# A change to a kernel

A Trainium2 kernel in raw Bass. Each change is traced through the code before it is run; then its result is given, and at the end why.

## The inputs

From the reference program:

~~~python
D_MODEL = 1024
BATCH = 1
SEQ = 512
DEPTH = 1
DEC_BATCH = 8
DEC_SEQ = 4
PAST_LEN = 1024
PAGE_SIZE = 128
HEAD_DIM = 64
N_HEADS = 8
KV_HEADS = 2
HPG = N_HEADS // KV_HEADS
ATTN_WIDTH = N_HEADS * HEAD_DIM
KV_WIDTH = KV_HEADS * HEAD_DIM
ROT_DIM = HEAD_DIM // 4
ROT_HALF = ROT_DIM // 2
ROPE_THETA = 500000.0
CMP_BLOCK = 32
CMP_STRIDE = 16
CMP_HIDDEN = 128
SEL_BLOCK = 64
TOP_N = 16
N_INIT_BLOCKS = 1
N_LOCAL_BLOCKS = 2
WINDOW = 512
QBLK = 128
GMLP_GROUPS = 4
CHUNK = 128
GMLP_GROUP_WIDTH = 128
GMLP_WIDTH = GMLP_GROUPS * GMLP_GROUP_WIDTH
N_BRANCH = 2
IN_WIDTH = ATTN_WIDTH + 6 * KV_WIDTH + 3 * N_HEADS + ATTN_WIDTH + 3 * GMLP_WIDTH + N_BRANCH * D_MODEL
NEG = -1e30
BIG = 1e30
EPS = 1e-6
kernel_name = 'nsa_gmlp_gated_hybrid_step'
~~~

The reference program's inputs, by name, type and shape:

~~~text
x_prompt: float32 [1, 512, 1024]
x_sample: float32 [8, 4, 1024]
cache_k_cmp: float32 [1, 80, 128, 2, 64]
cache_v_cmp: float32 [1, 80, 128, 2, 64]
cache_k_sel: float32 [1, 80, 128, 2, 64]
cache_v_sel: float32 [1, 80, 128, 2, 64]
cache_k_win: float32 [1, 8, 512, 2, 64]
cache_v_win: float32 [1, 8, 512, 2, 64]
page_table: int32 [8, 8]
norm_g: float32 [1, 1024]
w_in: float32 [1, 1024, 5400]
cmp_k_w1: float32 [1, 2048, 128]
cmp_k_b1: float32 [1, 128]
cmp_k_w2: float32 [1, 128, 64]
cmp_k_b2: float32 [1, 64]
cmp_v_w1: float32 [1, 2048, 128]
cmp_v_b1: float32 [1, 128]
cmp_v_w2: float32 [1, 128, 64]
cmp_v_b2: float32 [1, 64]
v_norm_g: float32 [1, 512]
v_norm_b: float32 [1, 512]
w_spatial: float32 [1, 4, 128, 128]
b_spatial: float32 [1, 4, 128]
w_pa: float32 [1, 512, 1024]
w_pb: float32 [1, 512, 1024]
w_o: float32 [1, 1024, 1024]
final_g: float32 [1024]
~~~

## The kernel

This version passes the check below. Parts that the changes do not touch are left out, as marked.

~~~python
from contextlib import ExitStack
import numpy as np
import concourse.bass as bass
from concourse import mybir
F32 = mybir.dt.float32
F32R = mybir.dt.float32r
I32 = mybir.dt.int32
U32 = mybir.dt.uint32
ALU = mybir.AluOpType
ACT = mybir.ActivationFunctionType
AX = mybir.AxisListType.X
P = 128
D = 1024
KD = D // P
TP, NB, TQ = 512, 8, 4
TS = NB * TQ
T = TP + TS
NT = TP // P
HALF = T // 2
G, J, H, DH = 2, 4, 8, 64
PAST, PAGE = 1024, 128
NCS = (PAST + TQ - 32) // 16 + 1
NCP = (TP - 32) // 16 + 1
NSEL = PAST // 64 + 1
QB = 4
NQ = NB // QB
NEG = -1e30
EPS = 1e-6
SCALE = DH ** -0.5
ROT = 16
# ... lines 31 to 42 left out
NRAW = 3
# ... lines 44 to 50 left out
NC_CONST = _layout([("ident", 128), ("causal", 512), ("cos_tok", 5 * ROT), ("sin_tok", 5 * ROT), ("cos_blk", NCS),
# ... lines 52 to 54 left out
def constants():
# ... lines 56 to 81 left out
    tok = np.arange(TS)
# ... lines 83 to 90 left out
    cs, ss = np.arange(NCS)[:, None] * 16, np.arange(NSEL)[None] * 64
# ... lines 92 to 104 left out
N_PARAM = _params([("norm_g", D), ("v_g", 512), ("v_b", 512), ("b_sp", 512), ("w2k", DH), ("w2kr", DH), ("w2v", DH),
                   ("b1k", 1), ("b1v", 1), ("b2k", 1), ("b2kr", 1), ("b2v", P)])
def plan():
    order, groups = [], []
    for s, (name, kind, _, _) in enumerate(SLOTS):
# ... lines 110 to 113 left out
    state = {"n": 0}
    def main(count):
        for _ in range(count):
            if state["n"] >= len(groups):
                return
            g = groups[state["n"]]
            order.append(g)
            state["n"] += 1
            first = next(n for n, x in enumerate(groups) if x[1] == g[1])
# ... lines 123 to 132 stand in the diff
    main(3)
    order += [("kT", 0)]
    main(2)
    order += [("rope", 1), ("gates",)]
    main(3)
    order += [("kT", 1), ("kTs",), ("wbd",)]
    main(3)
# ... lines 140 to 157 stand in the diff
            order += [("qkT", b)]
            main(1)
            order += [("qkS", b)]
# ... lines 161 to 192 stand in the diff
    pending = None
    for n in range(4):
        for d in range(4):
            for hf in range(2):
                order.append(("main", "wp", n, d, hf))
                if pending:
                    order.append(pending)
                    pending = None
                if n % 2:
                    pending = ("mlo", n // 2 * 4 + d, hf)
# ... lines 203 to 217 left out
ORDER, UNITS = plan()
# ... lines 219 to 224 left out
def t_uses(s):
    kind = s[0]
    if kind == "hT":
        return ["dve", "dve"]
    if kind in ("wsT", "wbd", "kT", "kTs", "qTs", "gr", "sp", "s_turn", "s_imp", "s_out", "cs"):
# ... lines 230 to 234 left out
    if kind == "qkT":
        return ["act", "dve", "act"]
    if kind == "s_pv":
# ... lines 238 to 244 stand in the diff
for _s in ORDER:
    T_AT[_s] = len(T_USE)
    T_USE += t_uses(_s)
RING = 3
LOADS = [(w, b) for w in ("kc", "vc") for b in list(range(NB)) + ["p"]] + \
        [(w, b) for b in range(NB) for w in ("ks", "kw")]
# ... lines 251 to 268 stand in the diff
    return max(n for n, x in enumerate(MAIN) if x[1] == sl) + 1
def hid_count(c):
    return [0, 2, 4, 5, 7, 9, 10][c]
# ... lines 272 to 274 left out
def nsa_gmlp_layer(nc, x_p, x_s, ck_cmp, cv_cmp, ck_sel, cv_sel, ck_win, cv_win, pages, w_in, w1k, w1v, w_sp,
# ... lines 276 to 279 left out
    with ctx:
        def sb(name, shape, dt=F32):
            return ctx.enter_context(nc.sbuf_tensor(name, shape, dt))
        def sem(name):
            return ctx.enter_context(nc.semaphore(name))
# ... lines 285 to 287 left out
        v_tok = sb("v_tok", [P, 2, NT + 1, P])
# ... lines 289 to 291 left out
        za = sb("za", [P, 4, T])
        cst = sb("cst", [P, NC_CONST])
        prm = sb("prm", [P, N_PARAM])
# ... lines 295 to 297 left out
        vc = sb("vc", [NCS, NB, P])
        kcp = sb("kcp", [P, G, NCP])
        vcp = sb("vcp", [NCP, P])
# ... lines 301 to 306 left out
        st = sb("st", [P, 128])
# ... lines 308 to 311 left out
        rows_sb = sb("rows_sb", [P, NB], U32)
        U = sb("U", [P, 13824])
        def cs(name, rows=P):
            return cst[0:rows, CONSTS[name][0]:CONSTS[name][1]]
        def pm(name, rows=P):
            return prm[0:rows, PARAMS[name][0]:PARAMS[name][1]]
        ident = cs("ident")
        penalty = penalty_sb[:, :]
        x_in = U[:, 0:5120].rearrange("p (i c) -> p i c", i=5)
        junk = U[:, 5120:6144]
        kq = U[:, 0:5120].rearrange("p (i c) -> p i c", i=5)
        vg = U[:, 5120:7680].rearrange("p (i c) -> p i c", i=5)
# ... lines 324 to 330 stand in the diff
        t1, t2 = U[:, 7680:7680 + 252], U[:, 7936:7936 + 252]
        rt = U[:, 13312:13824]
        vs = U[:, 0:4096].rearrange("p (b s d) -> p b s d", b=QB, s=8)
# ... lines 334 to 338 left out
        ps = U[:, 11264:12928]
        SEL, WIN, CMP = 0, 1056, 1600
        pb = U[:, 0:4096].rearrange("p (b j k) -> p b j k", b=2, j=J)
        ptb = U[:, 4096:6144].rearrange("p (r n) -> p r n", r=NPT)
# ... lines 343 to 345 left out
            n = 3 + 8 * b + d
            return sig[:, n if n < 16 else n - 16, :]
        wp = U[:, 0:4096].rearrange("p (r k c) -> p r k c", r=2, k=4)
# ... lines 349 to 355 stand in the diff
        v_loaded, wp_loaded = sem("v_loaded"), [sem("wp_loaded0"), sem("wp_loaded1")]
        xr_loaded, out_done, cmp_out = sem("xr_loaded"), sem("out_done"), sem("cmp_out")
        win_out, y_out = sem("win_out"), sem("y_out")
        rows_ready, ws_masked, rope_step = sem("rows_ready"), sem("ws_masked"), sem("rope_step")
        pads_zero, st_ready, mix_fn, pv_part, pt_used = (sem("pads_zero"), sem("st_ready"), sem("mix_fn"), sem("pv_part"),
                                                         sem("pt_used"))
        ssq_ready, root_in, root_done, h_ready = sem("ssq_ready"), sem("root_in"), sem("root_done"), sem("h_ready")
        hi_done, lo_done = sem("hi_done"), sem("lo_done")
        hT_hi, hT_lo = sem("hT_hi"), sem("hT_lo")
        main_done, main_act, main_dve = sem("main_done"), sem("main_act"), sem("main_dve")
        t_done, t_act, t_dve = sem("t_done"), sem("t_act"), sem("t_dve")
        gl_tanh, gate_ready = sem("gl_tanh"), sem("gate_ready")
# ... lines 368 to 374 stand in the diff
        s_bias, s_cexp, s_cp, s_pj, s_bias2, s_exp, s_p = (sem("s_bias"), sem("s_cexp"), sem("s_cp"), sem("s_pj"),
                                                           sem("s_bias2"), sem("s_exp"), sem("s_p"))
        o_done, o_row_ready, o_free = sem("o_done"), sem("o_row_ready"), sem("o_free")
        c_in, c_exp, c_p = sem("c_in"), sem("c_exp"), sem("c_p")
        p_scored, p_bias, p_masked, p_exp, p_scaled = (sem("p_scored"), sem("p_bias"), sem("p_masked"), sem("p_exp"),
                                                       sem("p_scaled"))
        mix_ready = sem("mix_ready")
        m_sum, m_hi, m_lo = sem("m_sum"), sem("m_hi"), sem("m_lo")
        f_ssq, f_ms, f_root, f_out = sem("f_ssq"), sem("f_ms"), sem("f_root"), sem("f_out")
        dve_step, act_step = sem("dve_step"), sem("act_step")
# ... lines 385 to 395 left out
        def wait_evacuated(eng, t):
            e = T_USE[t]
            eng.wait_ge(t_act if e == "act" else t_dve, count(T_USE, t + 1, e))
# ... lines 399 to 408 left out
        def tok(i):
            return slice(i * P, (i + 1) * P) if i < NT else slice(TP, T)
        def n_sp(i):
            return P if i < NT else TS
        def split_parts(sl, hf, r, w):
            ks = slice(4 * hf, 4 * hf + 4)
            hi, lo, x = w_hi[:, sl % 2, ks, 0:w], w_lo[:, sl % 2, ks, 0:w], raw[:, r, :, 0:w]
            if not SLOTS[sl][0].startswith("ZA"):
                return [(hi, lo, x)]
# ... lines 418 to 423 stand in the diff
        wo_dram = w_o.rearrange("(k p) n -> p k n", p=P)
        block = ctx.enter_context(nc.Block())
        @block.sync
        def _(sp):
            def load_raw(r):
                s, hf = divmod(r, 2)
                if s >= len(SLOTS):
                    return
                name, kind, c0, w = SLOTS[s]
                if r >= NRAW:
                    sp.wait_ge(lo_done, r - NRAW + 1)
                dst = raw[:, r % NRAW, :, 0:w]
                ks = slice(4 * hf, 4 * hf + 4)
                if name.startswith("ZA"):
                    n = int(name[2])
                    for g in range(G):
                        a = c0 + g * 256 + n * 128
                        sp.dma_start(raw[:, r % NRAW, :, g * 128:g * 128 + 128],
                                     w_dram[:, ks, a:a + 128]).then_inc(raw_loaded[r % NRAW], 16)
                elif kind == "wo":
# ... lines 444 to 456 stand in the diff
            n_win = 0
# ... lines 458 to 464 stand in the diff
                    sp.dma_start(w1_at[1], w1v.rearrange("(j p) n -> p j n", p=P)).then_inc(w1_loaded[1], 16)
                elif s[0] == "xt" and s[2] == 0 and s[1] % 3 < 2:
                    for b in range(2 * n_win, 2 * n_win + 2):
                        sp.dma_start(sk_win[b, 0:512 - TQ, :], ck_win[b, TQ:512, :]).then_inc(win_out, 16)
                        sp.dma_start(sv_win[b, 0:512 - TQ, :], cv_win[b, TQ:512, :]).then_inc(win_out, 16)
# ... lines 470 to 504 left out
        def _(pool):
# ... lines 506 to 537 left out
                pool.dma_start(dst_p.rearrange("(i p) c -> p i c", p=P), src_p).then_inc(done, 16)
                pool.dma_start(dst_s, src_s).then_inc(out_done, 16)
# ... lines 540 to 549 stand in the diff
                    pool.dma_start(ring[0:64, n % RING, :], src.rearrange("(m r) c -> m (r c)", r=8)).then_inc(done, 16)
                elif w == "kw":
                    pool.dma_start(ring[:, n % RING, 0:512], ck_win[b].rearrange("(m r) c -> m (r c)", r=4)).then_inc(done, 16)
                else:
                    src = {"kc": ck_cmp, "vc": cv_cmp, "ks": ck_sel}[w]
                    pool.indirect_dma_start(slot, None, src, bass.IndirectOffsetOnAxis(rows_sb[:, b:b + 1], 0)).then_inc(done, 16)
            loaded = [0]
            def load_upto(n):
                while loaded[0] < min(n, len(LOADS)):
                    load(loaded[0])
                    loaded[0] += 1
            new_rows = lambda d: d[:, 512 - TQ:512, :]
            for s in ORDER:
# ... lines 563 to 568 left out
                elif s[0] == "rope":
                    if s[1] < 2:
# ... lines 571 to 576 left out
                        else:
                            store(pk_win, new_rows(sk_win), kq[:, 0:NT, c0:c0 + 128], kq[0:TS, NT, c0:c0 + 128], out_done)
                            store(pv_win, new_rows(sv_win), v_tok[:, 1, 0:NT, :], v_tok[0:TS, 1, NT, :], out_done)
# ... lines 580 to 633 stand in the diff
                    act.wait_ge(raw_loaded[r % NRAW], raw_count(r))
                    if sl >= 2:
                        act.wait_ge(main_done, slot_used(sl - 2))
# ... lines 637 to 646 left out
                elif kind == "main" and s[1] != "wp":
# ... lines 648 to 653 left out
                    if mk == "tm":
                        i = s[2]
                        r = n_sp(i)
                        src = m[0:P, :] if i < NT else m[96:128, :]
# ... lines 658 to 687 left out
                elif kind == "gates":
                    wait_main_read(act, last_of("C0"))
                    nc.scalar.activation(gate[:, 0:NT, :], gate[:, 0:NT, :], ACT.Tanh, scale=0.5)
                    nc.scalar.activation(gate[0:TS, NT, :], gate[0:TS, NT, :], ACT.Tanh, scale=0.5).then_inc(gl_tanh, 1)
                elif kind == "qT":
# ... lines 693 to 712 stand in the diff
                    if c:
                        act.wait_ge(kc_done, c)
                    else:
                        act.wait_ge(rope_step, ROPE_STEPS[2])
                    if c % 3 < 2:
                        for g in range(G):
                            act.wait_ge(hid_sum, hid_count(c) + g + 1)
                            nc.scalar.activation(hid[:, g, :], S[g][:, 0:252], ACT.Gelu_apprx_tanh, bias=b1).then_inc(hid_ready, 1)
# ... lines 721 to 732 left out
                elif kind == "s_max":
                    q = s[1]
                    act.wait_ge(s_bias, q + 1)
                    nc.scalar.activation(ps[:, CMP:CMP + NCS], O[:, 0:NCS], ACT.Exp, bias=st[:, 31:32], scale=SCALE,
                                         accum_out=st[:, 32:33]).then_inc(s_cexp, 1)
                elif kind == "s_exp":
                    q = s[1]
                    act.wait_ge(s_bias2, q + 1)
                    nc.scalar.activation(ps[:, 0:1056], ps[:, 0:1056], ACT.Exp, bias=st[:, 46:47], scale=SCALE,
                                         accum_out=st[:, 48:49])
                    nc.scalar.activation(ps[:, WIN:WIN + 512], S[2][:, :], ACT.Exp, bias=st[:, 47:48], scale=SCALE,
                                         accum_out=st[:, 49:50])
                    nc.scalar.activation(ps[:, WIN + 512:WIN + 544], ps[:, WIN + 512:WIN + 544], ACT.Exp, bias=st[:, 47:48],
                                         scale=SCALE, accum_out=st[:, 50:51]).then_inc(s_exp, 1)
                elif kind == "s_pv":
                    for k in (1, 3):
                        act.wait_ge(t_done, t + k + 1)
                        dst = ptr[1]
                        if k == 3:
                            act.wait_ge(pv_part, 2 * s[1] + 1)
                        nc.scalar.copy(dst, TB[(t + k) % 2][:, :]).then_inc(t_act, 1)
# ... lines 754 to 756 left out
                elif kind in ("ct", "pt") and T_AT[s] < len(T_USE) and t_uses(s) == ["act"]:
                    act.wait_ge(t_done, t + 1)
                    r = PT_AT[s]
                    if r >= NPT:
# ... lines 761 to 767 stand in the diff
                    m = 80 + 20 * (u % 2)
                    for j in range(J):
                        ins = nc.scalar.activation(pb[:, u % 2, j, 0:n], pb[:, u % 2, j, 0:n], ACT.Exp, bias=st[:, m + 4 + j:m + 5 + j],
                                                   scale=SCALE, accum_out=st[:, m + 8 + j:m + 9 + j])
                    ins.then_inc(p_exp, 1)
                elif kind == "main" and s[1] == "wp" and s[2] % 2:
# ... lines 774 to 777 left out
                    nc.scalar.copy(h_hi[:, n // 2 * 4 + d, c], sig_at(0, n // 2 * 4 + d)[:, c]).then_inc(m_hi, 1)
                elif kind == "fin":
                    i = s[1]
                    k = [4, 0, 1, 2, 3].index(i)
                    r = slice(0, P) if i < NT else slice(96, 128)
# ... lines 783 to 789 stand in the diff
            steps = [0]
            def seq(ins):
# ... lines 792 to 813 stand in the diff
                    dve.wait_ge(hi_done, r + 1)
                    for hi, lo, x in split_parts(sl, hf, r % NRAW, w):
# ... lines 816 to 857 left out
                elif kind == "gr":
# ... lines 859 to 863 left out
                    v.tensor_reduce(gate_row[:, :, :], tmp[:, 0, 0:48].rearrange("p (q r h) -> p q r h", q=NQ, r=3), AX, ALU.add)\
                        .then_inc(t_dve, 1)
                elif kind == "ln":
                    for i in range(NT + 1):
# ... lines 868 to 870 left out
                        seq(v.bn_stats(st[0:r, 100:106], vg[0:r, i, :]))
                        seq(v.bn_aggr(st[0:r, 106:108], st[0:r, 100:106]))
# ... lines 873 to 880 stand in the diff
                        seq(v.tensor_scalar(x, x, st[0:r, 15 + i:16 + i], st[0:r, 25 + i:26 + i], ALU.subtract, ALU.mult))
                        seq(v.tensor_tensor(x, x, pm("v_g", r), ALU.mult))
                        v.tensor_tensor(x, x, pm("v_b", r), ALU.add).then_inc(vn_ready, 1)
                elif kind == "sp":
                    i = s[1]
                    dve.wait_ge(t_done, t + 1)
                    if i < NT:
                        v.tensor_tensor(sg[:, :, tok(i)], TB[t % 2][:, :].rearrange("p (g n) -> p g n", g=4),
                                        pm("b_sp").rearrange("p (g n) -> p g n", g=4), ALU.add).then_inc(t_dve, 1)
# ... lines 890 to 895 left out
                elif kind == "main" and s[1] != "wp" and SLOTS[s[1]][0][0] in "UZ":
# ... lines 897 to 906 left out
                    else:
# ... lines 908 to 911 left out
                        else:
                            v.scalar_tensor_tensor(f, f, 1.0, M[n % 2][:, 0:HALF], ALU.add, ALU.mult).then_inc(main_dve, 1)
                            wait_main_read(dve, s)
                            v.scalar_tensor_tensor(sg[:, tile, c], sg[:, tile, c], 0.5, f, ALU.mult, ALU.mult).then_inc(mix_fn, 1)
                elif kind == "xt" and T_USE[t] == "dve":
                    c, n = s[1], s[2]
                    dve.wait_ge(t_done, t + 1)
                    if n == 0 and c:
                        dve.wait_ge(hid_sum, hid_count(c))
# ... lines 921 to 932 stand in the diff
                    if c < 3:
                        nb, nn = (QB, NCS) if c < 2 else (1, NCP)
# ... lines 935 to 938 left out
                        if c < 2:
                            v.tensor_tensor(kcT[:, QB * c:QB * c + QB, :], t1.rearrange("p (b n) -> p b n", b=QB),
                                            t2.rearrange("p (b n) -> p b n", b=QB), ALU.add).then_inc(kc_ready, 1)
# ... lines 942 to 1007 left out
                elif kind == "s_pv":
                    q = s[1]
                    dve.wait_ge(t_done, t + 1)
                    tb = TB[t % 2]
# ... lines 1012 to 1054 left out
                elif kind in ("ct", "pt") and t_uses(s) == ["dve"]:
# ... lines 1056 to 1059 left out
                    rows = NCP if kind == "ct" else P
# ... lines 1061 to 1113 left out
                elif kind == "main" and SLOTS[s[1]][1] == "wo":
# ... lines 1115 to 1120 left out
                    v.scalar_tensor_tensor(x, M[n % 2][r, 0:256], 0.5, x, ALU.mult, ALU.add).then_inc(main_dve, 1)
                elif kind == "fin":
                    i = s[1]
                    k = [4, 0, 1, 2, 3].index(i)
                    r = slice(0, P) if i < NT else slice(96, 128)
# ... lines 1126 to 1132 stand in the diff
        def _(pe):
            mm = nc.tensor.matmul
            def passes(out, lhs, rhs, n):
# ... lines 1136 to 1139 left out
            for s in ORDER:
                kind = s[0]
                t = T_AT[s]
                tb = TB[t % 2]
                if kind in ("xt",) or t_uses(s):
                    wait_t_bank(pe, t)
                if kind == "hT":
                    i = s[1]
# ... lines 1148 to 1154 stand in the diff
                        for k in range(4):
                            kk = 4 * hf + k
                            ins = pe.transpose(TB[(t + hf) % 2][:, k * n:(k + 1) * n], x_in[0:n, i, kk * P:(kk + 1) * P], ident[0:n, 0:n])
                        ins.then_inc(t_done, 1)
                elif kind == "wsT":
                    pe.wait_ge(ws_masked, 1)
                    for g in range(4):
                        ins = pe.transpose(tb[:, g * P:(g + 1) * P], ws_raw[:, g, :], ident)
# ... lines 1163 to 1168 stand in the diff
                    pe.wait_ge(rope_step, ROPE_STEPS[s[1]])
                    for i in range(NT):
# ... lines 1171 to 1176 left out
                elif kind in ("qT", "qTs"):
# ... lines 1178 to 1180 left out
                    for j in range(J):
                        src = kq[0:n, i, 512 + j * P:512 + (j + 1) * P]
# ... lines 1183 to 1189 left out
                elif kind == "main":
# ... lines 1191 to 1206 left out
                    sl = s[1]
                    name, mk, _, w = SLOTS[sl]
                    pe.wait_ge(lo_done, 2 * sl + 2)
# ... lines 1210 to 1217 stand in the diff
                        ins = passes(out[:, 0:w], lambda a, k: hx[a][:, k, c], lambda b, k: wx[b][:, sl % 2, k, 0:w], KD)
                    else:
                        a_, hf = s[2], s[3]
# ... lines 1221 to 1223 left out
                elif kind == "sp":
# ... lines 1225 to 1227 left out
                    if i == NT:
                        wait_evacuated(pe, T_AT[("wbd",)])
                    for g in range(4):
                        w = wsT[:, g, :] if i < NT else w_bd[:, g, :]
                        ins = mm(tb[:, g * n:(g + 1) * n], vg[0:n, i, g * P:(g + 1) * P], w, start=True, stop=True)
                    ins.then_inc(t_done, 1)
# ... lines 1234 to 1248 stand in the diff
                    w, cc = part(c)
                    w1 = w1_at[c // 3]
                    pe.wait_ge(w1_loaded[c // 3], 16)
                    for k in range(8 if cc < 2 else 1):
                        if k >= (6 if cc < 2 else 0):
                            wait_evacuated(pe, T_AT[("xt", c, k)])
# ... lines 1255 to 1287 left out
                elif kind == "qkT":
                    b = s[1]
                    for k in range(3):
                        ld = LOAD_AT[("ks" if k < 2 else "kw", b)]
# ... lines 1292 to 1325 left out
                elif kind == "s_pv":
# ... lines 1327 to 1345 left out
                    for k in range(1, 4):
# ... lines 1347 to 1349 left out
                        src = (None, ptr[1], ptr[0], ptr[1])[k]
# ... lines 1351 to 1356 left out
                elif kind == "s_out":
                    pe.wait_ge(o_row_ready, s[1] + 1)
                    pe.transpose(tb[:, 0:P], o_row[:, :], ident).then_inc(t_done, 1)
                elif kind == "cs":
                    i = s[1]
                    if i == 0:
                        wait_evacuated(pe, T_AT[("qT", NT - 1)])
                        wait_evacuated(pe, T_AT[("kT", 1)])
                    for j in range(J):
                        ins = mm(tb[:, j * 2 * NCP:(j + 1) * 2 * NCP].rearrange("p (g n) -> p g n", g=G), qT[:, j, tok(i)], kcp[:, :, :], start=True, stop=True)
                    ins.then_inc(t_done, 1)
# ... lines 1368 to 1381 stand in the diff
                    i, g, y = UNITS[u]
                    n = (i + 1) * P
                    for j in range(J):
# ... lines 1385 to 1387 left out
                        if k == 0:
                            pe.wait_ge(s_exp, NQ)
                        mm(S[k % 3][:, 0:n], qT[:, j, tok(i)], k_pad[:, y, g, 0:n], start=True, stop=True).then_inc(p_scored, 1)
# ... lines 1391 to 1408 stand in the diff
def kernel(x_prompt, x_sample, cache_k_cmp, cache_v_cmp, cache_k_sel, cache_v_sel, cache_k_win, cache_v_win, page_table,
           norm_g, w_in, cmp_k_w1, cmp_k_b1, cmp_k_w2, cmp_k_b2, cmp_v_w1, cmp_v_b1, cmp_v_w2, cmp_v_b2,
           v_norm_g, v_norm_b, w_spatial, b_spatial, w_pa, w_pb, w_o, final_g):
# ... lines 1412 to 1414 left out
    def rows(a, n=P):
# ... lines 1416 to 1420 left out
    params = np.zeros((P, N_PARAM), np.float32)
# ... lines 1422 to 1438 left out
    for name, a in given:
        a = np.ascontiguousarray(a)
        arrays["in_" + name] = a
        args.append(nc.dram_tensor("in_" + name, a.shape, mybir.dt.from_np(a.dtype), kind="ExternalInput").ap())
# ... lines 1443 to 1452 left out
~~~

## The check

Each version is built for the chip and then run in the instruction-level simulator with its race detector on. The run must end, and the outputs must be finite and agree with the reference within bounds. A version can fail by a data race, a semaphore race, a deadlock, NaN or inf, wrong values, a read of memory that it has not written, or a refusal by the build. The simulator fills memory that was never written with NaN and refuses most reads of bytes that still belong to an earlier tile.

## Change 1, to the kernel above

~~~diff
--- before.py
+++ after.py
@@ -123,10 +123,15 @@
             at = state["n"] - 1 - first
             if g[1] >= 1 and at < 2:
                 order.append(("split", g[1] + 1, at))
-    order += [("norm",), ("split", 0, 0), ("split", 0, 1)]
-    order += [("hT", i) for i in range(NT + 1)]
-    order += [("split", 1, 0), ("split", 1, 1)]
-    main(5)
+    order += [("norm", 0), ("split", 0, 0), ("hT", 0), ("split", 0, 1), ("norm", 1)]
+    for i in range(NT + 1):
+        main(1)
+        if i < NT:
+            order += [("hT", i + 1)]
+        if i + 2 <= NT:
+            order += [("norm", i + 2)]
+        if i < 2:
+            order += [("split", 1, i)]
     order += [("out_cmp",), ("wsT",)]
     main(5)
     order += [("rope", 0)]
@@ -140,18 +145,24 @@
     order += [("gr",)]
     main(4)
     order += [("rope", 2)]
-    main(4)
+    main(3)
     order += [("qT", i) for i in range(NT)] + [("qTs",)]
-    main(6)
     for c in range(6):
-        if c == 0:
-            order += [("xt", c, n) for n in range(8)] + [("ln",), ("hid", c)]
-            order += [("sp", i) for i in range(NT + 1)]
-        else:
-            order += [("xt", c, n) for n in range(8 if c % 3 < 2 else 1)] + [("kc", c - 1)]
+        for n in range(8 if c % 3 < 2 else 1):
+            order += [("xt", c, n)]
+            if n % 2:
+                if c == 1 and n == 7:
+                    order += [("sp", i) for i in range(NT + 1)] + [("load_w1v",)]
+                main(0 if n == 1 and c % 3 == 0 else 1)
+                if c == 1 and n == 1:
+                    order += [("ln",)]
+                if c == 1 and n == 3:
+                    order += [("lnr",), ("ln2",)]
+            if c and n == (1 if c % 3 < 2 else 0):
+                order += [("kc", c - 1)]
+        if c % 3 == 2:
             main(1)
-            order += [("hid", c)]
-    main(1)
+        order += [("hid", c)]
     order += [("kc", 5)]
     for q in range(NQ):
         for b in range(QB * q, QB * q + QB):
@@ -161,32 +172,54 @@
         order += [("s_max", q)]
         main(1)
         order += [("s_turn", q)]
-        main(1 if q == 0 else 0)
+        main(1)
         order += [("s_imp", q)]
-        main(2 - q)
+        main(1)
         order += [("s_exp", q)]
-        main(2 - q)
+        main(1 - q)
         order += [("s_scale", q)]
-        main(1 - q)
         order += [("s_pv", q), ("s_out", q)]
-    assert state["n"] == 59
+    assert state["n"] <= 59
+    main(59 - state["n"])
     units = [(i, g, y) for i in range(NT) for g in range(G) for y in range(2)]
     limit = 35 + 8 + 16 + 16 + 10
+    pending = []
+    def products(keep):
+        while len(pending) > keep:
+            order.append(pending.pop(0))
+    def turn_unit(u):
+        for kt in range(units[u][0] + 1):
+            order.append(("pt", u, kt))
+            pending.append(("pp", u, kt))
+            products(2)
+    order += [("cs", 0)]
     for u, (i, g, y) in enumerate(units):
-        if g == 0 and y == 0:
-            order += [("cs", i)]
+        n = u % 4
         order += [("ps", u)]
+        if u:
+            order += [("pn", u - 1)]
+        else:
+            main(1)
+            order += [("cn", 0)]
         main(min(1, limit - state["n"]))
+        if n == 1:
+            order += [("cv", i, 0), ("cv", i, 1)]
         if u:
-            order += [("pt", u - 1, kt) for kt in range(units[u - 1][0] + 2)]
-        if g == 0 and y == 0:
+            turn_unit(u - 1)
+        if n == 0:
+            order += [("ct", i, 0), ("ct", i, 1)]
+        order += [("px", u)]
+        if n == 0:
+            products(0)
             order += [("oz", i - 1)] if i else []
-            order += [("cn", i)]
-        order += [("pn", u)]
-        main(min(1, limit - state["n"]))
-        if g == 0 and y == 0:
-            order += [("ct", i, 0), ("ct", i, 1)]
-    order += [("pt", len(units) - 1, kt) for kt in range(NT + 1)]
+        if n == 1 and i < NT - 1:
+            order += [("cs", i + 1)]
+        if n == 3 and i < NT - 1:
+            order += [("cn", i + 1)]
+    order += [("pn", len(units) - 1)]
+    main(min(1, limit - state["n"]))
+    turn_unit(len(units) - 1)
+    products(0)
     order += [("oz", NT - 1)]
     main(len(groups))
     order += [("load_wp", 0), ("load_wp", 1)]
@@ -238,7 +271,7 @@
         return ["dve", "act", "dve", "act"]
     if kind == "ct":
         return ["act" if s[2] else "dve"]
-    if kind == "pt" and s[2] <= UNITS[s[1]][0]:
+    if kind == "pt":
         return ["act" if (s[1] + s[2]) % 2 else "dve"]
     return []
 T_USE, T_AT = [], {}
@@ -251,18 +284,17 @@
 LOAD_AT = {x: n for n, x in enumerate(LOADS)}
 PT_AT = {}
 for _s in ORDER:
-    if _s[0] == "ct" or (_s[0] == "pt" and _s[2] <= UNITS[_s[1]][0]):
+    if _s[0] in ("ct", "pt"):
         PT_AT[_s] = len(PT_AT)
 NPT = 4
 def part(c):
     return ("kc" if c < 3 else "vc"), c % 3
-def packed_used(n):
-    w, b = LOADS[n]
+def load_freed(n):
+    w, b = LOADS[n - RING]
+    if w in ("ks", "kw"):
+        return T_AT[("qkT", b)] + (2 if w == "ks" else 3)
     c = (0 if w == "kc" else 3) + (2 if b == "p" else b // QB)
     return T_AT[("xt", c, 0 if b == "p" else 2 * (b % QB) + 1)] + 1
-def load_freed(n):
-    w, b = LOADS[n - RING]
-    return T_AT[("qkT", b)] + (2 if w == "ks" else 3)
 def raw_count(r):
     return sum(32 if SLOTS[n // 2][0].startswith("ZA") else 16 for n in range(r % NRAW, r + 1, NRAW))
 def slot_used(sl):
@@ -324,7 +356,6 @@
         ws_raw = U[:, 7680:8192].rearrange("p (g s) -> p g s", g=4)
         ring = U[:, 8192:11264].rearrange("p (r c) -> p r c", r=RING)
         w1_at = [U[:, 11264:13312].rearrange("p (j n) -> p j n", j=16), U[:, 4096:6144].rearrange("p (j n) -> p j n", j=16)]
-        packed = za[:, :, :].rearrange("p j t -> p (j t)")[:, 0:2048].rearrange("p (r c) -> p r c", r=2)
         xt = U[:, 0:4096].rearrange("p (q g m) -> p q g m", q=4, g=G)
         xtp = U[:, 0:512].rearrange("p (q g m) -> p q g m", q=4, g=G)
         hid = U[:, 13312:13312 + 504].rearrange("p (g n) -> p g n", g=G)
@@ -349,7 +380,9 @@
         xr = U[:, 0:5120].rearrange("p (i c) -> p i c", i=5)
         bank = [ctx.enter_context(nc.psum_tensor(n, [P, 512], F32)) for n in ("m0", "m1", "t0", "t1", "s0", "s1", "s2", "o")]
         M, TB, S, O = bank[0:2], bank[2:4], bank[4:7], bank[7]
-        x_loaded, const_loaded, small_loaded = sem("x_loaded"), sem("const_loaded"), sem("small_loaded")
+        x_loaded = [sem(f"x_loaded{n}") for n in range(NT + 1)]
+        norm_g_loaded, ident_loaded, const_loaded, small_loaded = (sem("norm_g_loaded"), sem("ident_loaded"),
+                                                                   sem("const_loaded"), sem("small_loaded"))
         raw_loaded = [sem(f"raw_loaded{n}") for n in range(NRAW)]
         w1_loaded = [sem("w1k_loaded"), sem("w1v_loaded")]
         ring_loaded = [sem(f"ring_loaded{n}") for n in range(RING)]
@@ -368,7 +401,6 @@
         var_ready, std_ready, vn_ready = sem("var_ready"), sem("std_ready"), sem("vn_ready")
         wsT_ready, kT_ready, new_ready, qbd_ready = sem("wsT_ready"), sem("kT_ready"), sem("new_ready"), sem("qbd_ready")
         wbd_ready = sem("wbd_ready")
-        repacked = sem("repacked")
         hid_sum, hid_ready, kc_done, kc_ready = sem("hid_sum"), sem("hid_ready"), sem("kc_done"), sem("kc_ready")
         act_fn = sem("act_fn")
         qk_done = sem("qk_done")
@@ -418,6 +450,13 @@
             xs = x.rearrange("p k (g j d) -> p k g j d", g=G, j=2)
             return [(*(a[:, :, j * P:(j + 1) * P].rearrange("p k (g d) -> p k g d", g=G) for a in (hi, lo)), xs[:, :, :, j, :])
                     for j in range(2)]
+        def xt_parts(c, n, tb):
+            if c % 3 == 2:
+                return [(xtp[64 * r:64 * r + 64, :, g, :], tb[64 * g:64 * g + 64, 256 * r:256 * r + 256].rearrange("p (q m) -> p q m", q=4))
+                        for r in range(2) for g in range(G)]
+            b, r = divmod(n, 2)
+            return [(xt[64 * r:64 * r + 64, :, g, b * P:(b + 1) * P], tb[64 * g:64 * g + 64, :].rearrange("p (q m) -> p q m", q=4))
+                    for g in range(G)]
         def last_of(name):
             return ("main", SLOT[name], NT, 0)
         w_dram = w_in.rearrange("(k p) n -> p k n", p=P)
@@ -444,13 +483,20 @@
                     sp.dma_start(dst, wo_dram[:, ks, c0:c0 + w]).then_inc(raw_loaded[r % NRAW], 16)
                 else:
                     sp.dma_start(dst, w_dram[:, ks, c0:c0 + w]).then_inc(raw_loaded[r % NRAW], 16)
-            for i in range(NT):
-                sp.dma_start(x_in[:, i, :], x_p[tok(i), :]).then_inc(x_loaded, 16)
-            sp.dma_start(x_in[0:TS, NT, :], x_s).then_inc(x_loaded, 16)
-            sp.dma_start(prm[:, 0:N_PARAM], params).then_inc(const_loaded, 16)
-            sp.dma_start(cst[:, :], consts).then_inc(const_loaded, 16)
-            for r in range(NRAW):
-                load_raw(r)
+            def load_x(i):
+                sp.dma_start(x_in[0:n_sp(i), i, :], x_p[tok(i), :] if i < NT else x_s).then_inc(x_loaded[i], 16)
+            load_x(0)
+            sp.dma_start(pm("norm_g"), params[:, 0:D]).then_inc(norm_g_loaded, 16)
+            sp.dma_start(ident, consts[:, 0:P]).then_inc(ident_loaded, 16)
+            load_raw(0)
+            load_raw(1)
+            load_x(1)
+            load_x(2)
+            load_raw(2)
+            load_x(3)
+            load_x(4)
+            sp.dma_start(prm[:, D:N_PARAM], params[:, D:N_PARAM]).then_inc(const_loaded, 16)
+            sp.dma_start(cst[:, P:NC_CONST], consts[:, P:NC_CONST]).then_inc(const_loaded, 16)
             sp.dma_start(pages_sb[:, :], pages).then_inc(small_loaded, 16)
             sp.dma_start(ws_raw, w_sp).then_inc(small_loaded, 16)
             sp.dma_start(w1_at[0], w1k.rearrange("(j p) n -> p j n", p=P)).then_inc(w1_loaded[0], 16)
@@ -458,7 +504,7 @@
             for s in ORDER:
                 if s[0] == "split":
                     load_raw(2 * s[1] + s[2] + NRAW)
-                elif s == ("hid", 0):
+                elif s == ("load_w1v",):
                     sp.wait_ge(vn_ready, NT + 1)
                     sp.wait_ge(t_done, T_AT[("sp", NT)] + 1)
                     sp.wait_ge(out_done, 16 * N_OUT)
@@ -540,10 +586,9 @@
             def load(n):
                 w, b = LOADS[n]
                 if n >= RING:
-                    if LOADS[n - RING][0] in ("kc", "vc"):
-                        pool.wait_ge(repacked, n - RING + 1)
-                    else:
-                        pool.wait_ge(t_done, load_freed(n))
+                    pool.wait_ge(t_done, load_freed(n))
+                if (w, b) == ("kc", "p"):
+                    pool.wait_ge(cmp_out, 32)
                 slot, done = ring[:, n % RING, :], ring_loaded[n % RING]
                 if b == "p":
                     src = pk_cmp if w == "kc" else pv_cmp
@@ -580,54 +625,40 @@
                     else:
                         wait_main_read(pool, last_of("A1"))
                         rope_all(512, H)
-                elif s == ("ln",):
+                elif s == ("ln2",):
                     pool.wait_ge(vn_ready, NT + 1)
                     pool.dma_start(s_chunk, vg[0:TS, NT, :]).then_inc(out_done, 16)
                 elif s[0] == "xt" and s[2] % 2 == 0:
                     w, c = part(s[1])
-                    n = LOAD_AT[(w, "p" if c == 2 else c * QB + s[2] // 2)]
-                    if n == 0:
-                        pool.wait_ge(cmp_out, 32)
-                    rows = P if c < 2 else 64
-                    pool.wait_ge(ring_loaded[n % RING], 16 * (n // RING + 1))
-                    if n >= 2:
-                        pool.wait_ge(t_done, packed_used(n - 2))
-                    for g in range(G):
-                        ins = pool.tensor_copy(packed[0:rows, n % 2, :].rearrange("p (q g r d) -> p q g r d", q=4, g=G, r=2)[:, :, g],
-                                               ring[0:rows, n % RING, :].rearrange("p (q r g d) -> p q r g d", q=4, r=2, g=G)[:, :, :, g, :])
-                    ins.then_inc(repacked, 1)
-                    load_upto(n + RING + 1)
+                    load_upto(LOAD_AT[(w, "p" if c == 2 else c * QB + s[2] // 2)] + RING + 1)
                 elif s[0] == "qkT":
                     b = s[1]
-                    if b % QB == 0:
-                        if b == 0:
-                            pool.wait_ge(hid_sum, 10)
-                            pool.wait_ge(kc_done, 6)
-                            pool.wait_ge(kc_ready, 6)
-                        else:
-                            pool.wait_ge(o_done, b // QB)
-                        for n in range(QB):
-                            pool.indirect_dma_start(U[:, n * 1024:n * 1024 + 1024], None, cv_sel,
-                                                    bass.IndirectOffsetOnAxis(rows_sb[:, b + n:b + n + 1], 0)).then_inc(v_loaded, 16)
-                            pool.dma_start(U[:, 4096 + n * 512:4608 + n * 512],
-                                           cv_win[b + n].rearrange("(m r) c -> m (r c)", r=4)).then_inc(v_loaded, 16)
                     load_upto(LOAD_AT[("ks", b)] + RING + 1)
+                    if b == 0:
+                        pool.wait_ge(hid_sum, 10)
+                        pool.wait_ge(kc_done, 6)
+                        pool.wait_ge(kc_ready, 6)
+                    elif b == QB:
+                        pool.wait_ge(o_done, 1)
+                    n = b % QB
+                    pool.indirect_dma_start(U[:, n * 1024:n * 1024 + 1024], None, cv_sel,
+                                            bass.IndirectOffsetOnAxis(rows_sb[:, b:b + 1], 0)).then_inc(v_loaded, 16)
+                    pool.dma_start(U[:, 4096 + n * 512:4608 + n * 512], cv_win[b].rearrange("(m r) c -> m (r c)", r=4)).then_inc(v_loaded, 16)
         @block.scalar
         def _(act):
             for s in ORDER:
                 kind = s[0]
                 t = T_AT[s]
                 if kind == "norm":
-                    act.wait_ge(x_loaded, 16 * 5)
-                    act.wait_ge(st_ready, 1)
-                    for i in range(NT + 1):
-                        r = n_sp(i)
-                        if i:
-                            act.wait_ge(ssq_ready, i)
-                        nc.scalar.activation(junk[0:r, :], x_in[0:r, i, :], ACT.Square,
-                                             accum_out=st[0:r, i:i + 1]).then_inc(ssq_ready, 1)
-                    act.wait_ge(root_in, 1)
-                    nc.scalar.activation(st[:, 5:10], st[:, 5:10], ACT.Sqrt).then_inc(root_done, 1)
+                    i = s[1]
+                    r = n_sp(i)
+                    act.wait_ge(x_loaded[i], 16)
+                    if i:
+                        act.wait_ge(ssq_ready, i)
+                    nc.scalar.activation(junk[0:r, :], x_in[0:r, i, :], ACT.Square,
+                                         accum_out=st[0:r, i:i + 1]).then_inc(ssq_ready, 1)
+                    act.wait_ge(root_in, i + 1)
+                    nc.scalar.activation(st[0:r, 10 + i:11 + i], st[0:r, 5 + i:6 + i], ACT.Sqrt).then_inc(root_done, 1)
                 elif kind == "split":
                     _, sl, hf = s
                     r, w = 2 * sl + hf, SLOTS[sl][3]
@@ -693,20 +724,20 @@
                     i = s[1]
                     act.wait_ge(t_done, t + 1)
                     nc.scalar.copy(qT[:, :, tok(i)], TB[t % 2][:, :].rearrange("p (j n) -> p j n", j=J)).then_inc(t_act, 1)
-                elif kind == "ln":
+                elif kind == "lnr":
                     act.wait_ge(var_ready, 1)
-                    nc.scalar.activation(st[:, 20:25], st[:, 20:25], ACT.Sqrt).then_inc(std_ready, 1)
+                    nc.scalar.activation(st[:, 25:30], st[:, 20:25], ACT.Sqrt).then_inc(std_ready, 1)
                 elif kind == "xt" and T_USE[t] == "act":
                     c, n = s[1], s[2]
                     act.wait_ge(t_done, t + 1)
-                    b, g = divmod(n, 2)
                     if n == 1 and c:
                         act.wait_ge(hid_sum, hid_count(c))
                     if n == 1 and c == 0:
                         act.wait_ge(out_done, 16 * (N_OUT - 1))
                         act.wait_ge(cmp_out, 32)
-                    nc.scalar.copy(xt[:, :, g, b * P:(b + 1) * P],
-                                   TB[t % 2][:, :].rearrange("p (q m) -> p q m", q=4)).then_inc(t_act, 1)
+                    for dst, src in xt_parts(c, n, TB[t % 2]):
+                        ins = nc.scalar.copy(dst, src)
+                    ins.then_inc(t_act, 1)
                 elif kind == "hid":
                     c = s[1]
                     b1 = pm("b1k" if c < 3 else "b1v")
@@ -761,7 +792,7 @@
                         act.wait_ge(pt_used, r - NPT + 1)
                     rows = NCP if kind == "ct" else P
                     nc.scalar.copy(ptb[0:rows, r % NPT, :], TB[t % 2][0:rows, :]).then_inc(t_act, 1)
-                elif kind == "ps":
+                elif kind == "px":
                     u = s[1]
                     n = (UNITS[u][0] + 1) * P
                     act.wait_ge(p_bias, u + 1)
@@ -783,7 +814,7 @@
                     wait_main_read(act, ("main", SLOT["WO3"], i, 0))
                     nc.scalar.activation(U[r, 5120:6144], xr[r, i, :], ACT.Square, accum_out=st[r, i:i + 1]).then_inc(f_ssq, 1)
                     act.wait_ge(f_ms, k + 1)
-                    nc.scalar.activation(st[r, 5 + i:6 + i], st[r, 5 + i:6 + i], ACT.Sqrt).then_inc(f_root, 1)
+                    nc.scalar.activation(st[r, 10 + i:11 + i], st[r, 5 + i:6 + i], ACT.Sqrt).then_inc(f_root, 1)
         @block.vector
         def _(dve):
             v = nc.vector
@@ -792,22 +823,31 @@
                 steps[0] += 1
                 ins.then_inc(dve_step, 1)
                 dve.wait_ge(dve_step, steps[0])
+            def inverse_root(root, x, a):
+                seq(v.reciprocal(root, root))
+                seq(v.tensor_tensor(a, root, root, ALU.mult))
+                seq(v.tensor_tensor(a, a, x, ALU.mult))
+                seq(v.tensor_scalar(a, a, -0.5, 1.5, ALU.mult, ALU.add))
+                seq(v.tensor_tensor(root, root, a, ALU.mult))
             for s in ORDER:
                 kind = s[0]
                 t = T_AT[s]
                 if kind == "norm":
-                    v.memset(st[:, 0:30], 1.0).then_inc(st_ready, 1)
+                    i = s[1]
+                    r = n_sp(i)
+                    if i == 0:
+                        seq(v.memset(st[:, 0:30], 1.0))
+                        dve.wait_ge(norm_g_loaded, 16)
+                    dve.wait_ge(ssq_ready, i + 1)
+                    v.tensor_scalar(st[0:r, 5 + i:6 + i], st[0:r, i:i + 1], 1.0 / D, EPS, ALU.mult, ALU.add).then_inc(root_in, 1)
+                    dve.wait_ge(root_done, i + 1)
+                    inverse_root(st[0:r, 10 + i:11 + i], st[0:r, 5 + i:6 + i], st[0:r, 120:121])
+                    v.scalar_tensor_tensor(x_in[0:r, i, :], x_in[0:r, i, :], st[0:r, 10 + i:11 + i], pm("norm_g", r),
+                                           ALU.mult, ALU.mult).then_inc(h_ready, 1)
+                elif kind == "out_cmp":
                     dve.wait_ge(small_loaded, 32)
                     dve.wait_ge(const_loaded, 32)
                     v.tensor_scalar(rows_sb[:, :], pages_sb[:, :], 16.0, cs("group_mod"), ALU.mult, ALU.add).then_inc(rows_ready, 1)
-                    dve.wait_ge(ssq_ready, NT + 1)
-                    v.tensor_scalar(st[:, 5:10], st[:, 0:5], 1.0 / D, EPS, ALU.mult, ALU.add).then_inc(root_in, 1)
-                    dve.wait_ge(root_done, 1)
-                    seq(v.reciprocal(st[:, 10:15], st[:, 5:10]))
-                    for i in range(NT + 1):
-                        r = n_sp(i)
-                        v.scalar_tensor_tensor(x_in[0:r, i, :], x_in[0:r, i, :], st[0:r, 10 + i:11 + i], pm("norm_g", r),
-                                               ALU.mult, ALU.mult).then_inc(h_ready, 1)
                 elif kind == "split":
                     _, sl, hf = s
                     r, w = 2 * sl + hf, SLOTS[sl][3]
@@ -873,8 +913,9 @@
                         seq(v.tensor_copy(st[0:r, 15 + i:16 + i], st[0:r, 106:107]))
                         ins = v.tensor_scalar(st[0:r, 20 + i:21 + i], st[0:r, 107:108], EPS, None, ALU.add)
                     ins.then_inc(var_ready, 1)
+                elif kind == "ln2":
                     dve.wait_ge(std_ready, 1)
-                    seq(v.reciprocal(st[:, 25:30], st[:, 20:25]))
+                    inverse_root(st[:, 25:30], st[:, 20:25], st[:, 120:125])
                     for i in range(NT + 1):
                         r = n_sp(i)
                         x = vg[0:r, i, :]
@@ -921,12 +962,9 @@
                     if c == 0 and n == 0:
                         dve.wait_ge(out_done, 16 * (N_OUT - 1))
                         dve.wait_ge(cmp_out, 32)
-                    if c % 3 == 2:
-                        v.tensor_copy(U[:, 0:512], TB[t % 2][:, :]).then_inc(t_dve, 1)
-                    else:
-                        b, g = divmod(n, 2)
-                        v.tensor_copy(xt[:, :, g, b * P:(b + 1) * P],
-                                      TB[t % 2][:, :].rearrange("p (q m) -> p q m", q=4)).then_inc(t_dve, 1)
+                    for dst, src in xt_parts(c, n, TB[t % 2]):
+                        ins = v.tensor_copy(dst, src)
+                    ins.then_inc(t_dve, 1)
                 elif kind == "kc":
                     c = s[1]
                     dve.wait_ge(kc_done, c + 1)
@@ -1126,7 +1164,7 @@
                     dve.wait_ge(f_ssq, k + 1)
                     v.tensor_scalar(st[r, 5 + i:6 + i], st[r, i:i + 1], 1.0 / D, EPS, ALU.mult, ALU.add).then_inc(f_ms, 1)
                     dve.wait_ge(f_root, k + 1)
-                    seq(v.reciprocal(st[r, 10 + i:11 + i], st[r, 5 + i:6 + i]))
+                    inverse_root(st[r, 10 + i:11 + i], st[r, 5 + i:6 + i], st[r, 120:121])
                     v.scalar_tensor_tensor(xr[r, i, :], xr[r, i, :], st[r, 10 + i:11 + i], pm("norm_g")[r], ALU.mult, ALU.mult)\
                         .then_inc(f_out, 1)
         @block.tensor
@@ -1148,7 +1186,7 @@
                     n = n_sp(i)
                     pe.wait_ge(h_ready, i + 1)
                     if i == 0:
-                        pe.wait_ge(const_loaded, 32)
+                        pe.wait_ge(ident_loaded, 16)
                     for hf in range(2):
                         if hf:
                             wait_t_bank(pe, t + hf)
@@ -1163,6 +1201,7 @@
                     ins.then_inc(t_done, 1)
                 elif kind == "wbd":
                     wait_evacuated(pe, T_AT[("wsT",)])
+                    pe.wait_ge(const_loaded, 32)
                     mm(tb[0:TS, 0:16].rearrange("p (g t) -> p g t", g=4), cs("repeat4", TQ), wsT[0:TQ, :, 0:TQ], start=True, stop=True)\
                         .then_inc(t_done, 1)
                 elif kind == "kT":
@@ -1210,8 +1249,8 @@
                     hx, wx = (h_hi, h_lo), (w_hi, w_lo)
                     if mk in ("tm", "wo"):
                         i = s[2]
-                        if s == ("main", 0, 0, 0):
-                            pe.wait_ge(t_dve, 10)
+                        if sl == 0:
+                            wait_evacuated(pe, T_AT[("hT", i)] + 1)
                         if mk == "wo":
                             pe.wait_ge(m_lo, 16)
                         c = tok(i) if i < NT else slice(T - P, T)
@@ -1234,15 +1273,17 @@
                 elif kind == "xt":
                     c, n = s[1], s[2]
                     w, cc = part(c)
-                    b, g = divmod(n, 2)
+                    b, r = divmod(n, 2)
                     ld = LOAD_AT[(w, "p" if cc == 2 else cc * QB + b)]
-                    pe.wait_ge(repacked, ld + 1)
+                    pe.wait_ge(ring_loaded[ld % RING], 16 * (ld // RING + 1))
+                    x = ring[:, ld % RING, :]
                     if cc < 2:
                         for q in range(4):
-                            ins = pe.transpose(tb[:, q * P:(q + 1) * P], packed[:, ld % 2, (2 * q + g) * P:(2 * q + g + 1) * P], ident)
+                            ins = pe.transpose(tb[:, q * P:(q + 1) * P], x[:, (2 * q + r) * P:(2 * q + r + 1) * P], ident)
                     else:
                         for k in range(8):
-                            ins = pe.transpose(tb[:, k * 64:k * 64 + 64], packed[0:64, ld % 2, k * P:(k + 1) * P], ident[0:64, 0:64])
+                            r, q = divmod(k, 4)
+                            ins = pe.transpose(tb[:, k * 64:k * 64 + 64], x[0:64, (2 * q + r) * P:(2 * q + r + 1) * P], ident[0:64, 0:64])
                     ins.then_inc(t_done, 1)
                 elif kind == "hid":
                     c = s[1]
@@ -1368,14 +1409,16 @@
                 elif kind == "ct":
                     i, g = s[1], s[2]
                     pe.wait_ge(c_p, i + 1)
-                    if g == 0 and i:
-                        pe.wait_ge(mix_ready, i)
                     for j in range(J):
                         c0 = (j * G + g) * NCP
                         ins = pe.transpose(tb[0:NCP, j * P:(j + 1) * P], cp[:, c0:c0 + NCP], ident)
                     ins.then_inc(t_done, 1)
-                    wait_evacuated(pe, t)
-                    mm(O[64 * g:64 * g + 64, :], vcp[:, g * DH:(g + 1) * DH], ptb[0:NCP, PT_AT[s] % NPT, :], start=True, stop=False,
+                elif kind == "cv":
+                    i, g = s[1], s[2]
+                    if g == 0 and i:
+                        pe.wait_ge(mix_ready, i)
+                    wait_evacuated(pe, T_AT[("ct", i, g)])
+                    mm(O[64 * g:64 * g + 64, :], vcp[:, g * DH:(g + 1) * DH], ptb[0:NCP, PT_AT[("ct", i, g)] % NPT, :], start=True, stop=False,
                        skip_group_check=True).then_inc(pt_used, 1)
                 elif kind == "ps":
                     u = s[1]
@@ -1391,18 +1434,17 @@
                 elif kind == "pt":
                     u, kt = s[1], s[2]
                     i, g, y = UNITS[u]
-                    if kt <= i:
-                        if kt == 0:
-                            pe.wait_ge(p_scaled, u + 1)
-                        for j in range(J):
-                            ins = pe.transpose(tb[:, j * P:(j + 1) * P], pb[:, u % 2, j, kt * P:(kt + 1) * P], ident)
-                        ins.then_inc(t_done, 1)
-                    if kt:
-                        k = kt - 1
-                        wait_evacuated(pe, T_AT[("pt", u, k)])
-                        ins = mm(O[64 * g:64 * g + 64, :], v_tok[:, y, k, g * DH:(g + 1) * DH], ptb[:, PT_AT[("pt", u, k)] % NPT, :],
-                                 start=False, stop=(y == 1 and k == i), skip_group_check=True)
-                        ins.then_inc(pt_used, 1)
+                    if kt == 0:
+                        pe.wait_ge(p_scaled, u + 1)
+                    for j in range(J):
+                        ins = pe.transpose(tb[:, j * P:(j + 1) * P], pb[:, u % 2, j, kt * P:(kt + 1) * P], ident)
+                    ins.then_inc(t_done, 1)
+                elif kind == "pp":
+                    u, k = s[1], s[2]
+                    i, g, y = UNITS[u]
+                    wait_evacuated(pe, T_AT[("pt", u, k)])
+                    mm(O[64 * g:64 * g + 64, :], v_tok[:, y, k, g * DH:(g + 1) * DH], ptb[:, PT_AT[("pt", u, k)] % NPT, :],
+                       start=False, stop=(y == 1 and k == i), skip_group_check=True).then_inc(pt_used, 1)
 OUTS = [("y_p", (TP, D)), ("y_s", (TS, D)), ("pk_cmp", (TP, P)), ("pv_cmp", (TP, P)), ("pk_sel", (TP, P)),
         ("pv_sel", (TP, P)), ("pk_win", (TP, P)), ("pv_win", (TP, P)), ("sk_cmp", (TS, P)), ("sv_cmp", (TS, P)),
         ("sk_sel", (TS, P)), ("sv_sel", (TS, P)), ("sk_win", (NB, 512, P)), ("sv_win", (NB, 512, P)), ("s_chunk", (TS, 512))]
~~~

### Trace

1. Hunks in order.
- `plan()` start: `("norm",)` becomes `("norm", i)` per tile, interleaved with `hT`, splits and `main(1)`.
- `plan()` middle: `xt` loop interleaves mains; `ln` splits into `ln`, `lnr`, `ln2`; `load_w1v` added.
- `plan()` end: `pp`, `cv`, `px` appear; `pt` now only transposes.
- `t_uses`/`PT_AT`: every `pt` uses a bank.
- `load_freed` covers kc/vc; `packed` and `repacked` go.
- `x_loaded` becomes five semaphores; `norm_g_loaded`, `ident_loaded` are new.
- `xt_parts` added; SP loads reordered, `prm` and `cst` loaded in two pieces.
- Pool: repacking gone, value loads issued per `qkT`.
- ACT: `norm` per tile, its Sqrt into `st[10+i]`; `lnr` into `st[25:30]`; `px` takes the exp.
- DVE: `inverse_root`, per-tile `norm`, constants waited in `out_cmp`, `ln2`.
- PE: `hT` waits `ident_loaded`; `wbd` waits `const_loaded`; slot 0 mains wait on `hT`; `xt` reads `ring`; `cv` and `pp` split out.

2. Plan start, by hand: `norm 0, split 0 0, hT 0, split 0 1, norm 1`; then i=0 gives main(1), hT 1, norm 2, split(1,0); i=1 gives main(1), hT 2, norm 3, split(1,1); i=2: main, hT 3, norm 4; i=3: main, hT 4; i=4: main. Each tile's norm precedes its hT. The main for tile i waits `wait_evacuated(pe, T_AT[("hT", i)] + 1)`, the second use of that hT. Both uses are `dve`, so the count includes the first. That order holds.

3. ACT on tile 0: it waits `x_loaded[0]` at 16, then Square writes `accum_out=st[0:r, 0:1]` and increments `ssq_ready`. DVE on tile 0: `seq(v.memset(st[:, 0:30], 1.0))`, then `norm_g_loaded`, then `ssq_ready >= 1`. Question: what orders the memset of column 0 before the Square's write of column 0? The memset increments only `dve_step`, which `seq` makes DVE itself wait on. The removed lines were `.then_inc(st_ready, 1)` on the memset and `act.wait_ge(st_ready, 1)` before the Square. The new ACT lines wait on `x_loaded[i]` and, for `i` nonzero, on `ssq_ready`.

4. Could another path supply that order? `x_loaded[0]` is incremented by SP's `load_x(0)`, first in SP's list and with no wait on DVE in the printed lines. Norm 0 is the first entry of ORDER, and the printed start of the ACT block goes straight into `for s in ORDER`. The DVE wait on `ssq_ready` comes after the memset, so it orders Square's finish before later DVE work, not the memset before Square. Engines run in parallel and meet only through semaphores, as the Trainium skill's big-picture page states. Both write `st[0:128, 0]`: a write-write pair with no edge between them. If the memset landed last, the sum would become 1.0; the likely timing puts the memset first, because the DMA takes about 2 us, yet nothing orders the two. This is a finding: a data race on `st`.

5. Later tiles: for i=1, ACT waits `ssq_ready >= 1`, its own increment, which guards `junk`. Before that, ACT at tile 0 waited `root_in >= 1`, which DVE increments after the `dve_step` wait on the memset. So column 1 onward is ordered after the memset; only tile 0's accumulator is exposed.

6. Rest of norm: DVE writes `st[5+i]`, ACT reads it after `root_in >= i+1` and writes `st[10+i]`, DVE waits `root_done >= i+1`. `inverse_root` uses `st[:,120]`, each line passing through `seq`. The probability scratch at `m = 80 + 20*(u%2)` is printed to column 112 (100+8+3+1), below 120. The multiply reads `pm("norm_g")` after `norm_g_loaded`. PE transposes after `h_ready` and `ident_loaded`. No further exposure.

7. Constants: `prm[:, D:]` and `cst[:, P:]` increment `const_loaded` to 32; DVE waits in `out_cmp`, PE in `wbd`. Other readers of them on Pool lie in lines left out. `params[:, 0:D]` equals `norm_g` only if PARAMS begins there, as its list does; ident is first in the constants layout.

8. Ring: for slot reuse Pool waits `t_done >= load_freed(n)`, the transposes of load n-3 (xt for kc/vc, qkT for ks/kw). For kc b=0 those are xt n=0 and n=1, and the value is `T_AT[xt,0,1]+1`, the second. PE waits `ring_loaded[ld % 3] >= 16*(ld//3+1)`. Slots are not reissued until their reader is done, so one slot's semaphore has one load in flight.

9. `xt_parts`: PE transposes ring columns `(2q+r)*128`, giving rows (g,d). The copy takes `tb[64g:64g+64]` to `xt[64r:64r+64, :, g]`, which is the old `(r d)` row order. For c%3 equal to 2, k = 4r+q lies at column 64k = 256r+64q, matching the slice. Single-input copies starting at 0 or 64, with fp32 PSUM reads; the values and places agree.

10. `ln`: `var_ready`, then ACT `lnr` reads 20:25 into 25:30, then `std_ready`, then `inverse_root` on 25:30 with 120:125 as scratch. Rows 32 and up of column 24 keep the memset's 1.0. `load_w1v` waits `vn_ready`, the last `sp` and all `out_done`, and U[4096:6144] meets `vg`, which those cover.

11. Prompt units: at u=4, `turn_unit(3)` leaves two `pp` pending, then ct(1,0) and ct(1,1) take the other two of four `ptb` slots. `products(0)` flushes the two, `oz(0)` follows, and cv runs at u=5. Use order equals `PT_AT` order, so `pt_used >= r-3` is exact. At u=1 cv opens `O` with `start=True` before any `pp` accumulates. Within O, start on g=0 and g=1 touches different quadrants, so neither clears the other. The DVE bodies of `pn`, `cn` and `oz` are left out.

12. Weighing: steps 3 and 4 show tile 0's `accum_out` write and the DVE memset with no edge on any schedule, at the very start of the program. No printed line closes it, and no deadlock or wrong index was found elsewhere. The race detector should report a write-write conflict on `st[:, 0]` before anything else.

Verdict before the run: it fails with a data race (chance of passing: 5 in 100).

### Result

The version failed with a data race.

~~~text
RaceCondition: Single-core race (core 0)
WRITE(st) without proper synchronization with prior op WRITE(st) which is DVE instruction #1, but this WRITE is only synchronized with DVE instructions through #0.
Prior Instruction I-1255 : DVE Memset out=[dt.float32@st_set:[[128, 128], [1, 30]]] mode=Const constant=1065353216  update:S[dve_step]++1
Current Instruction I-469 : ACT Activation wait:S[x_loaded0]>=16 out=[dt.float32@U_set+5120:[[13824, 128], [1, 1024]], dt.float32@st_set:[[128, 128], [1, 1]]] in=[dt.float32@U_set:[[13824, 128], [1, 1024]], 0, 1, 0] func=ActivationFunctionType.Square  update:S[ssq_ready]++1
~~~

## Trying a fix

Steps 3 and 4 already found this fault. The message's DVE instruction #1, I-1255, is `seq(v.memset(st[:, 0:30], 1.0))`; the ACT Square I-469 writes column 0 after waiting only for `x_loaded0`. ACT must wait for the memset; the declared, now unused `st_ready` can carry that edge.

~~~diff
--- before.py
+++ after.py
@@ -653,4 +653,5 @@
                     i = s[1]
                     r = n_sp(i)
+                    act.wait_ge(st_ready, 1)
                     act.wait_ge(x_loaded[i], 16)
                     if i:
@@ -837,5 +838,6 @@
                     r = n_sp(i)
                     if i == 0:
-                        seq(v.memset(st[:, 0:30], 1.0))
+                        v.memset(st[:, 0:30], 1.0).then_inc(st_ready, 1)
+                        dve.wait_ge(st_ready, 1)
                         dve.wait_ge(norm_g_loaded, 16)
                     dve.wait_ge(ssq_ready, i + 1)
~~~

The memset raises `st_ready`, and ACT waits for it before every Square, so column 0 and all later columns follow the memset. DVE waits for the same count and keeps its own order. `steps` and `dve_step` both lose one step and stay equal. No cycle arises, since the memset waits for nothing. The main risk is a second race that this first one hid, in the reordered mains or in buffers over `U` whose accesses are left out. Chance of passing: 72 in 100.

The patched version deadlocked.

~~~text
DeadlockException: Deadlock detected!
simulate(): machine quiescent with 25 timeline(s) still parked — deadlock:
  core 0 I-110: parked on SemWait { wait: SyncWait { sync_type: semaphore, id: 151, ant_name: Some("vn_ready"), wait_mode: sem_ge_imm, wait_value: Some(5), wait_reg: None }, receive_overhead_ns: 0 }
  core 0 I-1443: parked on SemWait { wait: SyncWait { sync_type: semaphore, id: 142, ant_name: Some("main_act"), wait_mode: sem_ge_imm, wait_value: Some(35), wait_reg: None }, receive_overhead_ns: 7 }
  core 0 I-1445: parked on DeviceAcquire { device: Engine { engine: DVE, component: WAIT_STAGE }, role: OTHER, parts: DeviceParts { mask: 65535, mode: 0 } }
  core 0 I-1447: parked on DeviceAcquire { device: Engine { engine: DVE, component: WAIT_STAGE }, role: OTHER, parts: DeviceParts { mask: 65535, mode: 0 } }
[cut]
~~~

### A second try, on top of the first

The first fault is gone, and another that it hid now shows. In the cut message I-1443 wants `main_act` 35, and I-1445 and I-1447 queue behind it at DVE's wait stage; I-110 wants `vn_ready` 5, which DVE raises in `ln2`. The old plan had 5+5+3+2+3+3+4+4+6 = 35 mains before `ln`. The new one has 28 before `xt`, three in c = 0 and one at c = 1, n = 1: 32. The left-out wait in `ln` is likely for the 35th main, the last `vg` tile. DVE stops there, the next `xt` evacuations need DVE, and mains stand behind them. Even `sp` has only 34 ahead. A repair can place `ln` after main 35, and must place `sp` before main 36, whose DVE part likely multiplies `sg`. Placing all after the main at n = 7 meets both and keeps every count.

~~~diff
--- before.py
+++ after.py
@@ -152,11 +152,8 @@
             order += [("xt", c, n)]
             if n % 2:
+                main(0 if n == 1 and c % 3 == 0 else 1)
                 if c == 1 and n == 7:
+                    order += [("ln",), ("lnr",), ("ln2",)]
                     order += [("sp", i) for i in range(NT + 1)] + [("load_w1v",)]
-                main(0 if n == 1 and c % 3 == 0 else 1)
-                if c == 1 and n == 1:
-                    order += [("ln",)]
-                if c == 1 and n == 3:
-                    order += [("lnr",), ("ln2",)]
             if c and n == (1 if c % 3 < 2 else 0):
                 order += [("kc", c - 1)]
~~~

At c = 1, n = 7 the 35th main is in the order before `ln`, so DVE's count can be reached without work that stands behind it. `lnr`, `ln2` and `sp` follow in dependency order, and the main total stays 59. `load_w1v` still precedes `("hid", 3)`. The risk is a later fault never reached so far: the interleaved prompt units, or a left-out wait that fitted another place. The counts agree closely, which outweighs that only moderately. Chance of passing: 66 in 100.

The patched version passed the check.

The runs confirm both edges: the race report goes with the first patch, the deadlock with the second; the patched version was not run on a chip. It cures both, though DVE's wait on `st_ready` is spare beside `ssq_ready`. It gives up the mains placed between `ln`, `ln2` and `sp`. That `ln` waits for main 35 and main 36 needs `sg` were guesses at left-out lines. Three more mains before `ln` alone would put mains 36 and 37 before `sp`, which would be wrong if the guess about `sg` holds; no run tested that.

## Why change 1 failed

The deciding rule for the race is in the code and the Trainium skill's big-picture page: engines run in parallel, and only a semaphore orders them. Before the change, `st_ready` on the memset and ACT's wait on it protected column 0. `seq` keeps order inside DVE alone. Later tiles are ordered through `root_in`, which DVE raises after its `ssq_ready` wait.

The second fault was one of program order. Every engine walks `ORDER`, so an entry that waits for a main placed after it holds back all later work of its engine, and the run stops if the main needs any of that work. The old plan kept `ln` behind 35 mains. The change put it behind 32, and the version passed once `ln` stood behind the 35th; that its left-out wait asks for that main remains likely.

On a chip the order is equally unguarded: a late memset would leave 1.0 as the sum of squares and scale tile 0 wrongly. The memset would likely finish before the input load lands, so harm is possible rather than certain (not run).

The trace in hindsight. The forecast of a data race was right. Steps 3 and 4 decided it, and step 5's exemption of later tiles agrees with the code.

The trace missed the second fault. Step 10 follows `ln`, `lnr` and `ln2` through their semaphores but never counts the mains ahead of them in `ORDER`, and step 12 reports that no deadlock was found elsewhere. The wait itself lies in left-out lines, yet the printed plan shows that three mains had moved behind `ln`, which called for a check.

Step 11's count of two pending products plus two `ct` transposes in four `ptb` slots stands. The pass of the patched version shows no fault in steps 6 to 9 and 11 under this check, though it tests none of them alone.

To carry over. When a semaphore increment is replaced by a helper that only the issuing engine waits on, list every other engine that waited on the old semaphore and check what now orders its accesses to the same bytes, reads and writes alike. When a shared order is rearranged, recount for each moved entry how many producers now stand ahead of it, and compare with the old count.
